# A change to a kernel

A Trainium2 kernel in Tile. Each change is traced through the code before it is run; then its result is given, and at the end why.

## The inputs

From the reference program:

~~~python
D_MODEL = 1024
BATCH = 1
SEQ = 512
DEPTH = 2
GRID_W = 64
CTX_LEN = 256
N_EVEN = (DEPTH + 1) // 2
N_ODD = DEPTH // 2
MLA_HEADS = 8
MLA_Q_RANK = 384
MLA_KV_RANK = 256
MLA_NOPE = 64
MLA_ROPE = 32
MLA_V = 64
MLA_QK = MLA_NOPE + MLA_ROPE
GQA_HEADS = 8
GQA_KV_HEADS = 2
GQA_DIM = 64
EVEN_SPLITS = (MLA_Q_RANK, MLA_KV_RANK, MLA_ROPE, GQA_HEADS * GQA_DIM,
               GQA_KV_HEADS * GQA_DIM, GQA_KV_HEADS * GQA_DIM)
EVEN_IN = sum(EVEN_SPLITS)
EVEN_MIX = MLA_HEADS * MLA_V + GQA_HEADS * GQA_DIM
MLSTM_HEADS = 8
MLSTM_QK = 64
MLSTM_V = 128
MLSTM_CONV = 3
MLSTM_CHUNK = 64
ODD_SPLITS = (2 * MLSTM_HEADS * MLSTM_QK, MLSTM_HEADS * MLSTM_V, MLSTM_HEADS * MLSTM_V, 4 * MLSTM_HEADS)
ODD_IN = sum(ODD_SPLITS)
D_FF = 2816
FFN_CONV = 3
Q_BLOCK = 128
ROPE_THETA = 10000.0
EPS = 1e-6
CHUNK = 64
N_A_LAYERS = DEPTH // 2
N_B_LAYERS = DEPTH - N_A_LAYERS
D_RNN = D_MODEL
N_LRU_BLOCKS = 8
LRU_BLOCK = D_RNN // N_LRU_BLOCKS
CONV_WIDTH = 4
LRU_C = 8.0
N_HEADS = 8
def setup_inputs(seed=0):
    out = dict(first_inputs(seed))
    for name, value in second_inputs(seed + 1).items():
        if name != "x":
            out[name + "_2"] = value
    return out
def setup_inputs(seed=0):
    import zlib
    import numpy as np
    out = dict(_drawn_inputs(seed))
    spreads = {}
    factors = {'norm1_g': 3.262,
     'ffn_conv_b': 7.068,
     'mla_qa_g': 8.0,
     'mla_kva_g': 7.062,
     'mla_q_g': 8.0,
     'mla_k_g': 8.0,
     'gqa_q_g': 8.0,
     'gqa_k_g': 8.0,
     'ml_conv_b': 7.579,
     'ml_out_g': 2.991,
     'ffn1_norm_2': 4.966,
     'ffn2_norm_2': 5.804,
     'mix_norm_2': 3.497,
     'rec_b_a_2': 8.0,
     'rec_b_x_2': 8.0,
     'kv_norm_2': 4.44,
     'k_norm_2': 8.0,
     'q_norm_2': 8.0,
     'lambda_q1_2': 6.787,
     'lambda_q2_2': 12.041,
     'sub_norm_2': 131.707}
    for name, (base, spread) in spreads.items():
        noise = np.random.default_rng([zlib.crc32(name.encode()), seed]).standard_normal(out[name].shape)
        drawn = base * np.exp(spread * noise) if base else spread * noise
        out[name] = __import__('jax').numpy.asarray(drawn.astype(out[name].dtype))
    for name, factor in factors.items():
        out[name] = (out[name] * factor).astype(out[name].dtype)
    return out
~~~

## The kernel

This version passes the check below. Parts that the changes do not touch are left out, as marked.

~~~python
import math
from contextlib import ExitStack
import numpy as np
import concourse.bacc as _bacc
import concourse.bass as bass
import concourse.tile as tile
from concourse import mybir
from concourse.bass_utils import run_bass_kernel_spmd
from concourse.masks import make_identity
F32 = mybir.dt.float32
F32R = mybir.dt.float32r
AF = mybir.ActivationFunctionType
# ... lines 13 to 16 left out
P = 128
D = 1024
NK = 8
T = 512
TC = 256
TT = T + TC
# ... lines 23 to 37 left out
class Stream:
    def __init__(self, nc, pool, nst, nhl):
        self.nc, self.pool, self.nst, self.nhl = nc, pool, nst, nhl
        self.req, self.i, self.nd, self.ns = [], 0, 0, 0
        self.st, self.hl = {}, {}
    def add(self, key, ap, raw=False):
        self.req.append((key, ap, raw))
    def _dma(self, j):
        ap = self.req[j][1]
        a, b = ap.shape[1], ap.shape[2]
        t = self.pool.tile([P, 1024], F32, tag="ws", bufs=self.nst, name=f"ws{j}")
# ... lines 49 to 51 left out
    def _split(self, j):
        t, a, b = self.st.pop(j)
        n = a * b
        if self.req[j][2]:
            self.hl[j] = t[:, :n].rearrange("p (a b) -> p a b", b=b)
            return
        h = self.pool.tile([P, 1024], F32R, tag="wh", bufs=self.nhl, name=f"wh{j}")
        l = self.pool.tile([P, 1024], F32R, tag="wl", bufs=self.nhl, name=f"wl{j}")
        self.nc.scalar.activation(h[:, :n], t[:, :n], AF.Copy)
        self.nc.vector.tensor_tensor(l[:, :n], t[:, :n], h[:, :n], ALU.subtract)
        self.hl[j] = tuple(z[:, :n].rearrange("p (a b) -> p a b", b=b) for z in (h, l))
    def spare(self, tag):
        self.nsp = getattr(self, "nsp", 0) + 1
        return self.pool.tile([P, 1024], F32, tag=tag, bufs=self.nhl, name=f"sp{self.nsp}")
# ... lines 66 to 79 left out
    def get(self, key, held=0):
        i = self.i
        assert self.req[i][0] == key, (self.req[i][0], key)
        self.i += 1
        self.advance(i, held)
        return self.hl.pop(i)
class Kernel:
    def __init__(self, tc, I, es):
        self.tc, self.nc, self.I, self.es = tc, tc.nc, I, es
        nc = self.nc
        self.cp = es.enter_context(tc.tile_pool(name="cp", bufs=1))
        self.wp = es.enter_context(tc.tile_pool(name="wp", bufs=1))
        self.tp = es.enter_context(tc.tile_pool(name="tp", bufs=1))
        self.uid = 0
        self.ps2 = es.enter_context(tc.tile_pool(name="ps2", bufs=1, space=PSUM))
        self.psx, self.nd = None, 0
        self.psum()
        es.callback(lambda: self.psx.close())
        self.dp = es.enter_context(tc.tile_pool(name="dp", bufs=1, space=DRAM))
        self.ws = Stream(nc, self.wp, 3, 4)
        self.ada_plan, self.ada_run = [], []
    def nm(self, s="t"):
        self.uid += 1
        return f"{s}_{self.uid}"
    def pool(self, name, side=None):
        s = ExitStack()
        p = s.enter_context(self.tc.tile_pool(name=name, bufs=1, side=side))
        return s, p
    def psum(self, **bufs):
        if self.psx is not None:
            self.psx.close()
# ... lines 111 to 119 left out
    def mps(self):
        return self.bank("M")
# ... lines 122 to 131 left out
    def vectors(self):
# ... lines 133 to 138 left out
        for name, n in VECS:
            self.vo[name] = o
            ap = self.I[name]
            k = len(ap.shape)
# ... lines 143 to 164 left out
    def vcols(self, first):
        nc = self.nc
        for t, c0, n in self.vgroups[:1] if first else self.vgroups[1:]:
            q = self.mps()
# ... lines 169 to 173 left out
    def mm3(self, out, w, k, x, sl, start, stop, nk):
        nc = self.nc
        wh, wl = w
        xh, xl = x
        nc.tensor.matmul(out, wh, xh[:, k, sl], start=start, stop=False)
        nc.tensor.matmul(out, wh, xl[:, k, sl], start=False, stop=False)
        nc.tensor.matmul(out, wl, xh[:, k, sl], start=False, stop=stop)
# ... lines 181 to 188 left out
    def fm(self, outs, w, x, nk=NK, k0=0, kw=0, first=True, last=True):
        nc = self.nc
        wh, wl = w
        xh, xl = x
        for k in range(nk):
            a = first and k == 0
            z = last and k == nk - 1
            for o, s in outs:
                nc.tensor.matmul(o, wh[:, kw + k], xh[:, k0 + k, s], start=a, stop=False)
            for o, s in outs:
                nc.tensor.matmul(o, wh[:, kw + k], xl[:, k0 + k, s], start=False, stop=False)
            for o, s in outs:
                nc.tensor.matmul(o, wl[:, kw + k], xh[:, k0 + k, s], start=False, stop=z)
    def sq_acc(self, acc, x, n, last):
        nc = self.nc
        if n == 0:
            nc.scalar.activation(acc, x, AF.Square)
            return
        t = self.tmp(T, tag="sq")
        nt = x.shape[-1]
        nc.scalar.activation(t[:, :nt], x, AF.Square)
        (nc.vector if last else nc.gpsimd).tensor_tensor(acc, acc, t[:, :nt], ALU.add)
    def rcols(self, acc, nt, eps=EPS, dim=D):
        nc = self.nc
        q = self.mps()
        for t in range(nt):
            nc.tensor.matmul(q[:, 2 * t:2 * t + 2], acc[:, t * P:(t + 1) * P], self.ones[:, :2],
# ... lines 216 to 228 left out
    def rbcast(self, d, nt, out):
        q = self.mps()
# ... lines 231 to 238 left out
    def deferred(self, gname, g0, eps=EPS):
# ... lines 240 to 243 left out
        d.acc = self.p512.tile([P, T], F32, tag="acc", bufs=1, name=self.nm("acc"))
        d.rB = None
        return d
    def feed(self, d, n, stats=True):
        g = self.v(d.g[0], d.g[1] + n)
        self.split(d.x[0][:, n], d.x[1][:, n], self.xT[:, n], scale=g)
        if stats:
            self.sq_acc(d.acc, self.xT[:, n], n, n == NK - 1)
    def stat1(self, d):
# ... lines 253 to 255 left out
        d.r = self.rcols(d.acc, 4, d.eps)
# ... lines 257 to 261 left out
        for gi, (m0, nm) in enumerate(GROUPS):
# ... lines 263 to 269 left out
        m0, nm = GROUPS[gi]
        for n in range(NK):
            self.ws.add((key, "d", gi, n), colblock(wd[m0 * P:(m0 + nm) * P], n * P))
    def down512(self, key, gi, hs, scale, on_x=None):
        nc = self.nc
        m0, nm = GROUPS[gi]
        for n in range(NK):
            wh, wl = self.ws.get((key, "d", gi, n))
            q = self.mps()
            for k in range(nm):
                hh, hl = hs[m0 + k]
                nc.tensor.matmul(q, wh[:, k], hh[:, :T], start=k == 0, stop=False)
                nc.tensor.matmul(q, wh[:, k], hl[:, :T], start=False, stop=False)
                nc.tensor.matmul(q, wl[:, k], hh[:, :T], start=False, stop=k == nm - 1)
# ... lines 284 to 286 left out
            if on_x is not None and gi == 3:
                on_x(n)
    def htiles(self, w=T):
        n = 8 if w == T else 7
        return (self.hp.tile([P, w], F32R, tag="hh", bufs=n, name=self.nm("hh")),
                self.hp.tile([P, w], F32R, tag="hl", bufs=n, name=self.nm("hl")))
    def swiglu(self, key, d, on_x):
        nc = self.nc
        hs = {}
        sl = slice(0, T)
        for gi, (m0, nm) in enumerate(GROUPS):
            for m in range(m0, m0 + nm):
                q = self.dbl()
                w = self.ws.get((key, "g", m))
                self.fm([(q[:, 0], sl)], w, d.x)
                if d.rB is None:
                    self.stat1(d)
                w = self.ws.get((key, "u", m))
                self.fm([(q[:, 1], sl)], w, d.x)
# ... lines 306 to 316 left out
        self.down512(key, 3, hs, 0.5, on_x)
# ... lines 318 to 321 left out
    def nat(self, key, nreq, x, tiles, outs, off=0, hooks={}, ada=0):
        nc = self.nc
        xh, xl = x
        for j in range(nreq):
            if j in hooks:
                hooks[j]()
            wh, wl = self.ws.get((key, j))
            kc = wh.shape[1]
            for kk in range(kc):
                k = j * kc + kk
                a, z = k == 0, (j == nreq - 1 and kk == kc - 1)
                for t, o in zip(tiles, outs):
                    s = slice(t * P, (t + 1) * P)
                    nc.tensor.matmul(o, xh[:, off + k, s], wh[:, kk], start=a, stop=False)
                    nc.tensor.matmul(o, xh[:, off + k, s], wl[:, kk], start=False, stop=False)
                    nc.tensor.matmul(o, xl[:, off + k, s], wh[:, kk], start=False, stop=z)
            self.ada(ada)
    def plan_nat(self, key, w, c0, n, kc, hooks={}, ada=0):
        nk = w.shape[0] // P
# ... lines 341 to 345 left out
    def rec_consts(self):
# ... lines 347 to 349 left out
        y, w, s, s2, acc, e = t
# ... lines 351 to 358 left out
        nc.vector.memset(acc, 1.0 / 17)
        for k in (15, 13, 11, 9, 7, 5, 3, 1):
            nc.vector.tensor_tensor(acc, acc, s2, ALU.mult)
            nc.vector.tensor_scalar(acc, acc, 1.0 / k, None, ALU.add)
        nc.vector.tensor_tensor(acc, acc, s, ALU.mult)
        nc.vector.tensor_scalar(y, y, 0.0, None, ALU.max)
        nc.vector.scalar_tensor_tensor(acc, acc, 2.0, y, ALU.mult, ALU.add)
        nc.vector.tensor_scalar(w, acc, 4.0, None, ALU.mult)
        nc.vector.tensor_scalar(s, acc, -8.0, None, ALU.mult)
        self.sp4, self.sp8 = w, s
    def plan_rec(self):
        I, ws = self.I, self.ws
# ... lines 371 to 389 left out
    def wout_k(self, key, x, k):
# ... lines 391 to 393 left out
        if k % 2 == 0:
            self.ww = self.ws.get((key, 0, k // 2))
        wh, wl = (w[:, k % 2] for w in self.ww)
        xh, xl = x
        for n in range(4):
            s = slice(n * P, (n + 1) * P)
            nc.tensor.matmul(self.wo[n], wh[:, s], xh[:, k], start=k == 0, stop=False)
            nc.tensor.matmul(self.wo[n], wh[:, s], xl[:, k], start=False, stop=False)
            nc.tensor.matmul(self.wo[n], wl[:, s], xh[:, k], start=False, stop=k == NK - 1)
    def wout_end(self, key, x, evac):
        for n in range(4):
            evac(n, self.wo[n])
        for n in range(4, NK):
            q = self.mps()
            self.fm([(q, slice(0, T))], self.ws.get((key, n)), x)
            evac(n, q)
    def rec(self, d, on_x):
        nc, tc = self.nc, self.tc
        es, rp = self.pool("rp", "right")
        sl = slice(0, T)
        R = rp.tile([P, NK, T], F32, name="R")
        X = rp.tile([P, NK, T], F32, name="X")
        def gates(m):
            w = (self.ws.get(("ra", m)), self.ws.get(("rx", m), 1))
            q = self.dbl()
            for i in range(2):
                self.fm([(q[:, i], sl)], w[i], self.rx_hl[m % 2], nk=1)
            nc.scalar.activation(R[:, m], q[:, 0], AF.Sigmoid, bias=self.v("rec_b_a_2", m))
            g = self.tmp(T, tag="tb")
            nc.scalar.activation(g, q[:, 1], AF.Sigmoid, bias=self.v("rec_b_x_2", m))
# ... lines 424 to 427 left out
        for m in range(NK):
            w = self.ws.get(("rr", m))
            q = self.dbl()
            self.fm([(q[:, 0], sl)], w, d.x)
# ... lines 432 to 459 left out
        for m in range(NK):
            w = self.ws.get(("rg", m))
            q = self.dbl()
            self.fm([(q[:, 0], sl)], w, d.x)
# ... lines 464 to 467 left out
        hl = self.acts512()
        for m in range(NK):
            nc.scalar.activation(R[:, m], R[:, m], AF.Sqrt)
        for m in range(NK):
# ... lines 472 to 476 left out
            self.split(hl[0][:, m], hl[1][:, m], X[:, m])
        def evac(n, q):
            nc.vector.tensor_tensor(self.xT[:, n], q, self.xT[:, n], ALU.add)
            on_x(n)
        for k in range(NK):
            self.wout_k("ro", hl, k)
        self.wout_end("ro", hl, evac)
        es.close()
# ... lines 485 to 494 left out
    def rope_gain(self, tabs, gain, blocks):
        nc = self.nc
        C, S = tabs
        nt, n = C.shape[1], C.shape[2]
# ... lines 499 to 508 left out
    def rope(self, out, src, C, S, blocks, tag, out2=None):
        nc = self.nc
        h, n = src.shape[1], src.shape[2]
# ... lines 512 to 532 left out
        I = self.I
# ... lines 534 to 540 left out
    def kv(self, d):
        nc, I = self.nc, self.I
        es, kp = self.pool("kp", "right")
# ... lines 544 to 571 left out
        es.close()
    def lam_consts(self):
        nc, cp, I = self.nc, self.cp, self.I
        v = cp.tile([P, 4, 64], F32, name="lamv")
        for i, n in enumerate(("lambda_q1_2", "lambda_k1_2", "lambda_q2_2", "lambda_k2_2")):
            ap = I[n]
            if len(ap.shape) == 2:
# ... lines 579 to 602 left out
        I = self.I
# ... lines 604 to 613 left out
    def hn_bcast(self, d):
        d["rB"] = q = self.mps()
        self.nc.tensor.matmul(q, self.ones, d.pop("dg")[:, :T], start=True, stop=True)
    def diff(self, d, on_x):
        nc, I = self.nc, self.I
        p5 = self.p512
        es, ap = self.pool("ap", "right")
# ... lines 621 to 629 left out
        def load_v(h):
            V[h] = ap.tile([P, 4, P], F32, tag="dv", bufs=2, name=self.nm("dv"))
            nc.sync.dma_start(V[h], self.Vd[:, h * P:(h + 1) * P].rearrange("(t p) e -> p t e", p=P))
        def load(h):
            kn[h] = ap.tile([P, 4, 2, 2, 64], F32, tag="kn", bufs=2, name=self.nm("kn"))
            nc.sync.dma_start(kn[h], self.Kd[:, 2 * h:2 * h + 2].rearrange("(t p) c u e -> p t c u e", p=P))
        for h in range(2):
            load(h)
            load_v(h)
# ... lines 639 to 665 left out
        hl = self.acts512()
        units = [(h, i) for h in range(8) for i in range(4)]
        U = [dict(W=(i + 1) * P) for h, i in units]
# ... lines 669 to 706 left out
        def PV(u):
# ... lines 708 to 712 left out
            if i == 3 and h + 2 < 8:
                load_v(h + 2)
# ... lines 715 to 729 left out
        def preT(u):
            h, p = (u + 5) // 4, (u + 5) % 4
            if h < 8 and p < 3:
                U[u]["pre"] = piece(h, p, self.bank("B"))
                if p == 2 and h + 2 < 8:
                    load(h + 2)
        def preH(u):
            for src, hi, lo in U[u].get("pre", ()):
# ... lines 738 to 757 left out
        def n5h(h):
            nc.scalar.activation(hl[0][:, h], st[h]["f"], AF.Copy, scale=g)
        def n5l(h):
            nc.vector.scalar_tensor_tensor(hl[1][:, h], st[h].pop("f"), g, hl[0][:, h].bitcast(F32), ALU.mult,
# ... lines 762 to 764 left out
        def first(p):
            for src, hi, lo in piece(0, p, self.mps()):
# ... lines 767 to 789 left out
        load(2)
# ... lines 791 to 800 left out
        self.pipeline(len(units), ((3, Cp), (1, preH), (8, last(n5h)), (0, X), (1, R), (1, preL), (8, last(n5l)),
                                   (5, Ev), (5, last(n1)), (6, last(n2)), (7, last(n3)), (0, bg),
                                   (-1, S_), (0, preT), (7, last(n4)), (2, Tr), (4, PV)),
                      lambda i: self.wout_k("wo", hl, i) if i < NK - 1 else None)
        self.psum()
        def evac(n, q):
            nc.vector.tensor_tensor(self.xT[:, n], q, self.xT[:, n], ALU.add)
            on_x(n)
        self.wout_k("wo", hl, NK - 1)
        self.wout_end("wo", hl, evac)
        es.close()
# ... lines 812 to 835 left out
    def ada(self, n, flush=True):
        nc = self.nc
        for i in range(n):
# ... lines 839 to 841 left out
            if j == 0:
                self.ada_q = self.mps()
            q = self.ada_q
            w = self.ws.get(("ada", layer, piece, h, j))
# ... lines 846 to 855 left out
    def ada_flush(self):
        nc = self.nc
        for layer, piece, h, row in self.pending:
            q = self.mps()
# ... lines 860 to 874 left out
    def parts(self, ctx):
        r = [(0, slice(0, T), self.xT)]
        if ctx:
            r.append((1, slice(T, TT), self.cT))
        return r
    def mod_sq(self, acc, n, ctx):
        nc = self.nc
        for who, s, x in self.parts(ctx):
            if n == 0:
                nc.scalar.activation(acc[:, s], x[:, n], AF.Square)
            else:
                w = s.stop - s.start
                t = self.tmp(T, tag="sq")
                nc.scalar.activation(t[:, :w], x[:, n], AF.Square)
                (nc.vector if n == NK - 1 else nc.gpsimd).tensor_tensor(acc[:, s], acc[:, s], t[:, :w], ALU.add)
    def mod_rB(self, pool, acc, ctx):
        nt = 6 if ctx else 4
        r = self.rcols(acc, nt)
# ... lines 893 to 916 left out
        I = self.I
        wu, wd = I["ffn_w_up"][layer], I["ffn_w_down"][layer]
        for gi, (m0, nm) in enumerate(GROUPS):
# ... lines 920 to 932 left out
    def cffn(self, layer, x, ctx, on_x):
        nc = self.nc
        hs = {}
        lat, cs = slice(0, T), slice(T, TT)
        W = TT if ctx else T
        key = ("cf", layer)
        for gi, (m0, nm) in enumerate(GROUPS):
            for m in range(m0, m0 + nm):
                q = self.dbl()
                c = self.mps() if ctx else None
                for i, kk in enumerate(("cg", "cu")):
                    outs = [(q[:, i], lat)]
                    if ctx:
                        outs.append((c[:, i * TC:(i + 1) * TC], cs))
                    self.fm(outs, self.ws.get((kk, layer, m)), x)
# ... lines 948 to 950 left out
                self.conv3(a[:, lat], q[:, 0], cw, cb, T)
# ... lines 952 to 954 left out
                nc.vector.tensor_tensor(a[:, lat], a[:, lat], q[:, 1], ALU.mult)
# ... lines 956 to 959 left out
                if m == m0 and gi:
                    self.cdown(layer, gi - 1, hs, ctx, on_x)
                if m % 4 == 2:
                    self.ada(4)
        self.cdown(layer, 3, hs, ctx, on_x)
    def cdown(self, layer, gi, hs, ctx, on_x):
        nc = self.nc
        m0, nm = GROUPS[gi]
        for n in range(NK):
            wh, wl = self.ws.get((("cf", layer), "d", gi, n))
            q = self.dbl()
            outs = [(q[:, 0], slice(0, T))]
            if ctx:
                outs.append((q[:, 1, :TC], slice(T, TT)))
            for k in range(nm):
                for i, (w, h) in enumerate(((wh, 0), (wh, 1), (wl, 0))):
# ... lines 976 to 980 left out
            if gi == 3:
                on_x(n)
    def x_tile(self, t):
        I = self.I
# ... lines 985 to 1015 left out
    def start_half(self, x, raw, h):
# ... lines 1017 to 1019 left out
        s = slice(4 * h, 4 * h + 4)
# ... lines 1021 to 1023 left out
        def affine(i):
# ... lines 1025 to 1027 left out
            for who, c in ((0, slice(0, 4)), (1, slice(4, 6))):
# ... lines 1029 to 1034 left out
        I = self.I
# ... lines 1036 to 1071 left out
    def attn(self):
        nc, I = self.nc, self.I
        esC, pC = self.pool("attC", "right")
        scM = pC.tile([P, 6, 8], F32, name="scM")
        kr6 = pC.tile([P, 6, 32], F32, name="kr6")
        esO, pO = self.pool("attO", "right")
        O = pO.tile([P, 6, D], F32, name="attO")
        esG, pG = self.pool("attG", "right")
# ... lines 1080 to 1083 left out
        esD, pD = self.pool("attD", "right")
        Kd = pD.tile([P, 6, 2, 2, 64], F32, name="gkd")
        esM, pM = self.pool("attM", "right")
        M = pM.tile([P, 6, 384], F32, name="rawM")
        es7, p7 = self.pool("p7", "left")
# ... lines 1089 to 1159 left out
        es7.close()
        esL, pL = self.pool("attL", "left")
        lh = pL.tile([P, 5, TT], F32R, name="lath")
        ll = pL.tile([P, 5, TT], F32R, name="latl")
        esg, pg = self.pool("attg", "left")
        kh = pg.tile([P, 2, TT], F32R, name="gkh")
        kl = pg.tile([P, 2, TT], F32R, name="gkl")
# ... lines 1167 to 1172 left out
        esM.close()
        for c in range(2):
# ... lines 1175 to 1177 left out
            self.split(kh[:, c], kl[:, c], b[:, :TT])
            self.ada(2)
        esD.close()
# ... lines 1181 to 1184 left out
        def prep_g(h, i, b):
# ... lines 1186 to 1189 left out
            if i == 0:
                qs = pg.tile([P, 2, TT], F32R, tag="qs", bufs=2, name=self.nm("qs"))
# ... lines 1192 to 1198 left out
            for c in range(2):
                o = slice(t0 * P, t1 * P)
# ... lines 1201 to 1213 left out
        def scores_g(h, t, b, c0, c1):
            a, g = st[h]["q"][:, t * P:(t + 1) * P], h // 4
            nc.tensor.matmul(b[:, c0:c1], a, kh[:, g, c0:c1], start=True, stop=False)
            nc.tensor.matmul(b[:, c0:c1], a, kl[:, g, c0:c1], start=False, stop=True)
# ... lines 1218 to 1228 left out
        def scores_m(h, t, b, c0, c1):
            (qh, kh_), (ql, kl_) = ((z[:, 0], z[:, 1]) for z in st[8 + h]["qk"])
            ts_ = slice(t * P, (t + 1) * P)
# ... lines 1232 to 1235 left out
        def run(prep, scores, value, sc, c0):
            self.psum(A=2, B=1, V=1)
            esW, pW = self.pool(self.nm("attW"), "left")
# ... lines 1239 to 1298 left out
            def preH(u):
                for src, dst, *g in U[u].get("pre", ()):
# ... lines 1301 to 1314 left out
            esW.close()
            self.psum()
        run(prep_g, scores_g, lambda h, j: G2[:, j, 128 + h // 4 * 64:192 + h // 4 * 64], scG, 512)
        esg.close()
        esG.close()
        esN, pN = self.pool("attN", "right")
        Q = pN.tile([P, 6, 8, 96], F32, name="mq")
        K = pN.tile([P, 6, 8, 96], F32, name="mk")
        V = pN.tile([P, 6, 8, 64], F32, name="mv")
        w = [self.ws.get(("aq", k), k) for k in range(3)]
        late = None
        for t in range(6):
            b = self.dbl()
            bf = b.rearrange("p a b -> p (a b)")
            s = slice(t * P, (t + 1) * P)
            for k in range(3):
                wh, wl = w[k][0][:, 0], w[k][1][:, 0]
                for c0, c1 in ((0, 512), (512, 768)):
                    o = bf[:, c0:c1]
                    nc.tensor.matmul(o, lh[:, k, s], wh[:, c0:c1], start=k == 0, stop=False)
                    nc.tensor.matmul(o, lh[:, k, s], wl[:, c0:c1], start=False, stop=False)
                    nc.tensor.matmul(o, ll[:, k, s], wh[:, c0:c1], start=False, stop=k == 2)
# ... lines 1337 to 1352 left out
        w = [self.ws.get(("ak", k), k) for k in range(2)]
        late = None
        for t in range(6):
            b = self.dbl()
            s = slice(t * P, (t + 1) * P)
            for k in range(2):
                wh, wl = w[k][0][:, 0], w[k][1][:, 0]
                for i in range(2):
                    cs = slice(i * 512, (i + 1) * 512)
                    nc.tensor.matmul(b[:, i], lh[:, 3 + k, s], wh[:, cs], start=k == 0, stop=False)
                    nc.tensor.matmul(b[:, i], lh[:, 3 + k, s], wl[:, cs], start=False, stop=False)
                    nc.tensor.matmul(b[:, i], ll[:, 3 + k, s], wh[:, cs], start=False, stop=k == 1)
# ... lines 1365 to 1391 left out
        esL.close()
        esm, pm = self.pool("attm", "right")
        run(prep_m, scores_m, lambda h, j: V[:, j, h], scM, 0)
        esm.close()
        esN.close()
        self.O = O
        return esO, esC
    def attn_out(self, esO, openx, px):
        nc = self.nc
        openx()
        eh, ph = self.pool("aoh", "left")
        xh = ph.tile([P, NK, TT], F32R, name="aoxh")
        xl = ph.tile([P, NK, TT], F32R, name="aoxl")
        for t in range(6):
# ... lines 1406 to 1408 left out
            o = slice(t * P, (t + 1) * P)
            self.split(xh[:, :, o], xl[:, :, o], b.rearrange("p (n q) -> p n q", q=P))
        for e in esO:
            e.close()
        for n in range(NK):
            wh, wl = self.ws.get(("ao", n))
            q = self.dbl() if n else self.bank("D")
            outs = ((q[:, 0], slice(0, T)), (q[:, 1, :TC], slice(T, TT)))
            self.fm(outs, (wh, wl), (xh, xl))
# ... lines 1418 to 1421 left out
            px(n)
        eh.close()
    def load_x1(self):
        nc = self.nc
        for t in range(6):
            w = self.ws.get(("x1", t))[:, 0]
# ... lines 1428 to 1430 left out
            o = self.xT[:, :, t * P:(t + 1) * P] if t < 4 else self.cT[:, :, (t - 4) * P:(t - 3) * P]
            qv = q.rearrange("p (n s) -> p n s", s=P)
            if t % 2:
                nc.vector.tensor_copy(o, qv)
            else:
                nc.scalar.activation(o, qv, AF.Copy)
    def plan_mlstm(self, ada=()):
        I, ws = self.I, self.ws
        self.ada_jobs(*((1, p) for p in ada))
        w = I["ml_w_in"][0]
        ws.add(("mg",), colblock(w, 3072, 32))
        for c in (4, 5, 6, 7, 0, 1, 2, 3):
            ws.add(("mqk", c), colblock(w, c * P))
        for h in range(2):
            self.plan_nat(("mv", h), w, 1024 + h * 512, 512, 2, ada=2)
        for c in range(8):
            ws.add(("mo", c), colblock(w, 2048 + c * P))
        self.plan_wout("mw", I["ml_w_out"][0])
    def ml_gates(self, x, pg):
        nc, I = self.nc, self.I
        R = 40
        st = []
        w = self.ws.get(("mg",))
        for i in range(2):
            g = pg.tile([P, 8, 104], F32R, name=f"mgw{i}")
            nc.scalar.activation(g, self.ones.unsqueeze(1)[:, :, 0:104].to_broadcast([P, 8, 104]), AF.Copy, scale=0.0)
            for r, c in ((0, 8), (32, 24), (64, 0), (96, 16)):
                nc.scalar.activation(g[:, :, r:r + 8], w[i][:, :, c:c + 8].bitcast(F32), AF.Copy)
            st.append(g)
        q = self.dbl()
        self.fm([(q[0:104, 0], slice(0, T)), (q[0:104, 1, :TC], slice(T, TT))], st, x)
        bias = pg.tile([P, 2], F32, name="mgb")
        nc.vector.memset(bias, 0.0)
        gb = I["ml_gate_b"][0]
        for col, r, c in ((0, 0, 8), (0, 32, 24), (1, 0, 0), (1, 32, 16)):
            nc.gpsimd.dma_start(bias[r:r + 8, col:col + 1], gb[c:c + 8].unsqueeze(1))
        qf = q.rearrange("p a b -> p (a b)")
        f, i, e, F, U = (pg.tile([R, TT], F32, name=f"mg{k}") for k in "fieFU")
        nc.scalar.activation(f, qf[0:R, :TT], AF.Identity, bias=bias[0:R, 0:1])
        nc.scalar.activation(i, qf[64:64 + R, :TT], AF.Copy)
        nc.vector.tensor_scalar(i, i, bias[0:R, 1:2], None, ALU.add)
        nc.vector.scalar_tensor_tensor(e, f, -1.0, f, ALU.mult, ALU.max)
        nc.scalar.activation(e, e, AF.Exp, scale=-1.0)
        nc.scalar.activation(e, e, AF.Ln, bias=1.0)
        nc.vector.scalar_tensor_tensor(f, f, 0.0, e, ALU.min, ALU.subtract)
        z = pg.tile([R, T], F32, name="mgz")
        nc.vector.memset(z, 0.0)
        nc.vector.memset(F, 0.0)
        rows = ((slice(0, 8), 1), (slice(32, 40), -1))
        for r, d in rows:
            for c0, n in ((0, T), (T, TC)):
                sl = slice(c0, c0 + n)
                nc.vector.tensor_tensor_scan(F[r, sl][:, ::d], f[r, sl][:, ::d], z[r, :n], 0.0, ALU.add, ALU.add)
        tot, m0 = pg.tile([R, 1], F32, name="mgt"), pg.tile([R, 1], F32, name="mgm0")
        nc.vector.memset(tot, 0.0)
        nc.vector.tensor_copy(tot[0:8], F[0:8, TT - 1:TT])
        nc.vector.tensor_copy(tot[32:40], F[32:40, T:T + 1])
        nc.vector.tensor_tensor(U, i, F, ALU.subtract)
        nc.vector.tensor_scalar(U[:, T:], U[:, T:], tot, None, ALU.add)
        nc.vector.tensor_reduce(m0, U[:, T:], AX.X, ALU.max)
        nc.vector.tensor_tensor(m0, m0, tot, ALU.max)
        R4 = pg.tile([P, T], F32, name="mgR4")
        nc.vector.memset(R4, 0.0)
        for r, d in rows:
            nc.vector.tensor_tensor_scan(R4[r][:, ::d], z[r], U[r, 0:T][:, ::d], m0[r], ALU.add, ALU.max)
        nc.vector.tensor_tensor(R4[64:64 + R], R4[0:R], F[:, 0:T], ALU.add)
        self.Ud = self.dp.tile([2, 8, TT], F32, name="Ud")
        nc.gpsimd.dma_start(self.Ud[0, :, 0:TC], U[0:8, T:])
        nc.gpsimd.dma_start(self.Ud[0, :, TC:], U[0:8, 0:T])
        nc.gpsimd.dma_start(self.Ud[1, :, 0:T], U[32:40, 0:T])
        nc.gpsimd.dma_start(self.Ud[1, :, T:], U[32:40, T:])
        return R4
    def ml_cols(self, R4, pool):
        nc = self.nc
        b = self.mps()
        for t in range(4):
            nc.tensor.transpose(b[:, t * P:(t + 1) * P], R4[:, t * P:(t + 1) * P], self.ident)
        bv = b.rearrange("p (t r) -> p t r", r=P)
        self.nM = pool.tile([P, 4, 40], F32, name="mlnM")
# ... lines 1510 to 1530 stand in the diff
            W = T
            if isk:
                self.conv3(a[:, cs], q[:, 1, :TC], cw, cb, TC)
                W = TT
            nc.scalar.activation(a[:, :W], a[:, :W], AF.Silu)
            if isk:
                nc.gpsimd.dma_start(self.kd[c - 4, :, TC:], a[:, lat])
# ... lines 1538 to 1544 stand in the diff
            for t in range(6):
                v = pi.tile([P, 512], F32, tag="mvn", bufs=2, name=self.nm("mvn"))
                if t % 2:
                    nc.vector.tensor_copy(v, o[t])
                else:
# ... lines 1550 to 1585 stand in the diff
            s["so"] = til([P, T], "mos", 2)
            nc.sync.dma_start(s["so"], self.od[h])
        def masks(h):
            s = st[h]
            s["dm"] = dm = dms[h % 2].rearrange("p (d j s) -> p d j s", d=2, s=P)
            for d, (c0, sg) in enumerate(((TC, 1), (0, -1))):
                nc.gpsimd.affine_select(dm[:, d], s["U"][:, d, c0:c0 + T].rearrange("p (j s) -> p j s", s=P),
                                        pattern=[[0, 4], [-sg, P]], compare_op=ALU.is_ge, fill=-1e30, base=0,
# ... lines 1594 to 1607 stand in the diff
            nc.vector.tensor_tensor(s["q"][64:128], s.pop("qf"), s["q"][0:64], ALU.subtract)
        def S_(u):
            h, j = units[u]
            s = st[h]
            U[u]["s"] = b = self.bank("D").rearrange("p a b -> p (a b)")
            a = s["q"][:, j * P:(j + 1) * P]
            for k in (slice(0, T), slice(T, TT)):
                nc.tensor.matmul(b[:, k], a, s["kh"][:, k], start=True, stop=False)
                nc.tensor.matmul(b[:, k], a, s["kl"][:, k], start=False, stop=True)
        def decay(u):
            h, j = units[u]
            d, E, dm = U[u], st[h]["U"], st[h]["dm"]
            e = til([P, 1152], "mE", 5)
            c, Wf = d["c"], d["Wf"]
            d["f"], d["b"] = f, b = e[:, :Wf], e[:, Wf:Wf + d["Wb"]]
            bf, bb = self.nM[:, j, h:h + 1], self.nM[:, j, 32 + h:33 + h]
            nc.scalar.activation(f[:, :c], E[:, 0, :c], AF.Exp, bias=bf)
            nc.scalar.activation(f[:, c:], dm[:, 0, j], AF.Exp, bias=bf)
            nc.scalar.activation(b[:, :P], dm[:, 1, j], AF.Exp, bias=bb)
            nc.scalar.activation(b[:, P:], E[:, 1, P * (j + 1):], AF.Exp, bias=bb)
        def M(u):
            h, j = units[u]
            d = U[u]
            q, f, b = d.pop("s"), d["f"], d["b"]
            den = til([P, 4], "mden", 3)
            n = d["Wb"] - TC
            for i, (o, c) in enumerate(((b[:, n:], slice(0, TC)), (b[:, :n], slice(d["c"], TT)), (f, slice(0, d["Wf"])))):
                nc.vector.scalar_tensor_tensor(o, q[:, c], 0.125, o, ALU.mult, ALU.mult, accum_out=den[:, 2 - i:3 - i])
            nc.vector.tensor_tensor(den[:, 1:2], den[:, 1:2], den[:, 2:3], ALU.add)
            den = den[:, 0:2]
            d["r"] = r = self.tmp(2, tag="mb", bufs=3)
            nc.vector.scalar_tensor_tensor(r, den, -1.0, den, ALU.mult, ALU.max)
            nc.vector.tensor_tensor(r, r, self.em[:, j, h:h + 33:32], ALU.max)
            nc.vector.reciprocal(r, r)
        def R(u):
            d = U[u]
            r, f, b, c, Wb = d.pop("r"), d["f"], d["b"], d["c"], d["Wb"]
            nc.gpsimd.tensor_scalar(f, f, r[:, 0:1], 1.0, ALU.mult, ALU.mult)
            nc.gpsimd.tensor_scalar(b, b, r[:, 1:2], 1.0, ALU.mult, ALU.mult)
            nc.gpsimd.tensor_tensor(f[:, c:], f[:, c:], b[:, :P], ALU.add)
            nc.gpsimd.tensor_tensor(f[:, :TC], f[:, :TC], b[:, Wb - TC:], ALU.add)
        def Tr(u):
            h, j = units[u]
            f, b = U[u].pop("f"), U[u].pop("b")
            U[u]["t"] = q = self.bank("T").rearrange("p a b -> p (a b)")
            for t in range(6):
                src = f[:, t * P:(t + 1) * P] if t <= j + 2 else b[:, (t - j - 2) * P:(t - j - 1) * P]
                nc.tensor.transpose(q[:, t * P:(t + 1) * P], src, self.ident)
        def CpA(u):
            U[u]["p"] = p = til([P, TT], "mP", 2)
            nc.scalar.activation(p, U[u].pop("t")[:, :TT], AF.Copy)
        def PV(u):
            h, j = units[u]
            U[u]["o"] = q = self.bank("V")[:, 0:P]
            p = U[u].pop("p")
            for t in range(6):
                nc.tensor.matmul(q, p[:, t * P:(t + 1) * P], st[h]["v"][:, t], start=t == 0, stop=t == 5)
        def Ev(u):
            h, j = units[u]
            s, o = st[h], U[u].pop("o")
            if j == 0:
                s["O"], s["ss"] = til([P, 4, P], "mO", 2), til([P, 4], "mss", 2)
            nc.scalar.activation(s["O"][:, j], o, AF.Copy)
            nc.scalar.activation(self.tmp(T, tag="sq")[:, :P], o, AF.Square, accum_out=s["ss"][:, j:j + 1])
        def n2(h):
            ss = st[h].pop("ss")
            st[h]["r"] = r = self.tmp(8, tag="rh")
            self.powm(r[:, :4], ss[:, :4], 1.0 / P, EPS, 4)
        def n3(h):
            O = st[h]["O"]
            nc.vector.tensor_tensor(O, O, st[h].pop("r")[:, :4].unsqueeze(2).to_broadcast([P, 4, P]), ALU.mult)
        def n4(h):
            st[h]["f"] = b = self.bank("B")
            O = st[h].pop("O")
            for t in range(4):
                nc.tensor.transpose(b[:, t * P:(t + 1) * P], O[:, t], self.ident)
        def n5(h):
            st[h]["t"] = t = self.tmp(T, tag="tb")
            nc.vector.scalar_tensor_tensor(t, st[h].pop("f"), self.v("ml_out_g", h), st[h].pop("so"), ALU.mult, ALU.mult)
        def n6h(h):
            nc.scalar.activation(hl[0][:, h], st[h]["t"], AF.Copy)
        def n6l(h):
            nc.vector.tensor_tensor(hl[1][:, h], st[h].pop("t"), hl[0][:, h], ALU.subtract)
        def at(k, f, dh=0):
# ... lines 1692 to 1708 stand in the diff
        self.pipeline(len(units), ((3, CpA), (4, Ev), (-2, decay), (0, at(0, keysH, 1)), (0, at(1, queriesH, 1)),
                                   (10, last(n6h)), (5, last(n2)), (0, M), (0, at(1, keysL, 1)),
                                   (0, at(2, queriesL, 1)), (8, last(n3)), (12, last(n6l)), (1, R),
                                   (0, at(1, masks, 1)), (9, last(n4)), (-1, S_), (2, Tr), (3, PV), (9, last(n5)),
                                   (0, at(2, load, 2)), (3, at(3, load_v, 2)), (4, last(load_o))),
                      lambda i: self.wout_k("mw", hl, min(i, 6)) if i < 6 or i == 8 else None)
        self.psum()
        def evac(n, q):
            nc.vector.scalar_tensor_tensor(self.xT[:, n], q, self.mod(1, 2, n, 0), self.xT[:, n], ALU.mult, ALU.add)
            on_x(n)
# ... lines 1719 to 1724 stand in the diff
        def plan_sw(key, f, layer):
            self.plan_swiglu(key, I[f % "gate"][layer], I[f % "up"][layer], I[f % "down"][layer])
        self.plan_start()
        self.plan_attn()
        self.ada_jobs((0, 5))
        self.plan_ada(8)
        self.plan_cffn(0, ada=((1, 1), (1, 0)))
        self.ada_jobs((1, 2))
        self.plan_ada(8)
        self.plan_mlstm(ada=(4, 3))
        self.ada_jobs((1, 5))
        self.plan_ada(8)
        self.plan_cffn(1)
        plan_sw("a", f1, 0)
        self.plan_rec()
        plan_sw("b", f2, 0)
        self.plan_kv()
        plan_sw("c", f1, 1)
        self.plan_diff()
        plan_sw("d", f2, 1)
        self.vectors()
        esO = self.attn()
        def openx():
            self.px = es.enter_context(tc.tile_pool(name="px", bufs=1))
            self.xT = self.px.tile([P, NK, T], F32, name="xT")
            self.esc, pc = self.pool("pc", "left")
            self.cT = pc.tile([P, NK, TC], F32, name="cT")
            self.acc = pc.tile([P, TT], F32, name="accm")
        self.attn_out(esO, openx, lambda n: self.mod_sq(self.acc, n, True))
        es7, p7 = self.pool("p7b", "right")
        x7 = (p7.tile([P, NK, TT], F32R, name="x7h"), p7.tile([P, NK, TT], F32R, name="x7l"))
        esh, self.hp = self.pool("hp0", "right")
        self.mod_norm(x7, 0, 4, 3, "norm2_g", True)
        self.cffn(0, x7, True, lambda n: self.mod_sq(self.acc, n, True))
# ... lines 1759 to 1768 stand in the diff
            f()
            eh.close()
        x5 = self.acts512()
        self.mod_norm(x5, 1, 4, 3, "norm2_g", False)
        d = self.deferred("ffn1_norm_2", 0)
        ffn(lambda: self.cffn(1, x5, False, lambda n: self.feed(d, n)))
        self.rec_consts()
        self.lam_consts()
        d2 = self.deferred("mix_norm_2", 0)
        ffn(lambda: self.swiglu("a", d, lambda n: self.feed(d2, n)))
        d3 = self.deferred("ffn2_norm_2", 0)
        self.rec(d2, lambda n: self.feed(d3, n))
        d4 = self.deferred("kv_norm_2", 0)
        d5 = self.deferred("ffn1_norm_2", 8)
        d5.acc = d4.acc
        def both(n):
            self.feed(d4, n)
            self.feed(d5, n, False)
        ffn(lambda: self.swiglu("b", d3, both))
        self.kv(d4)
        d5.r, d5.dg = d4.r, None
        d6 = self.deferred("mix_norm_2", 8)
        ffn(lambda: self.swiglu("c", d5, lambda n: self.feed(d6, n)))
        d7 = self.deferred("ffn2_norm_2", 8)
        self.diff(d6, lambda n: self.feed(d7, n))
        ffn(lambda: self.swiglu("d", d7, None))
        for t in range(4):
            for h in range(2):
                q = self.mps()
                for n in range(4):
                    nc.tensor.transpose(q[:, n * P:(n + 1) * P], self.xT[:, h * 4 + n, t * P:(t + 1) * P], self.ident)
                o = self.tmp(T, tag="ta" if h else "tb")
                if h:
                    nc.vector.tensor_copy(o, q)
                else:
                    nc.scalar.activation(o, q, AF.Copy)
                nc.sync.dma_start(out[0, t * P:(t + 1) * P, h * T:(h + 1) * T], o)
    def mod_norm(self, x, layer, psc, psh, gname, ctx):
        self.ada(4, False)
        nt = 6 if ctx else 4
        a = self.scale_cols(layer, psc, gname, f"a{layer}{psc}")
        r = self.rcols(self.acc, nt)
        d = self.tmp(TT, tag="diag", bufs=1)
        dv = d[:, :nt * P].rearrange("p (t q) -> p t q", q=P)
        self.nc.vector.tensor_tensor(dv, self.ident.unsqueeze(1).to_broadcast([P, nt, P]),
                                     r[:, :nt].unsqueeze(2).to_broadcast([P, nt, P]), ALU.mult)
        self.ada(4, False)
        rB = self.mod_rB2(d, ctx)
        for n in range(NK):
            self.mod_chunk(x, n, rB, a, layer, psh, ctx)
        self.ada_flush()
    def mod_rB2(self, d, ctx):
        nc = self.nc
        q = self.dbl()
        rB = self.tmp(TT, tag="ca", bufs=3)
        nc.tensor.matmul(q[:, 0], self.ones, d[:, :T], start=True, stop=True)
        nc.scalar.activation(rB[:, :T], q[:, 0], AF.Copy)
        if ctx:
            nc.tensor.matmul(q[:, 1, :TC], self.ones, d[:, T:TT], start=True, stop=True)
            nc.scalar.activation(rB[:, T:], q[:, 1, :TC], AF.Copy)
        return rB
def inv_freq(k, n):
    return (10000.0 ** (-k.astype(np.float64) / n)).astype(np.float32)
def cos_sin(ang, sg):
    a = ang.astype(np.float64)
    return np.cos(a).astype(np.float32), (np.sin(a) * sg).astype(np.float32)
def axial(n_tokens, rot):
    rows = n_tokens // 64
    row = np.repeat(np.arange(rows), 64).astype(np.float32)
    col = np.tile(np.arange(64), rows).astype(np.float32)
    nf = rot // 4
    inv = inv_freq(np.arange(nf), nf)
    ar, ac = row[:, None] * inv, col[:, None] * inv
    return cos_sin(np.concatenate([ar, ar, ac, ac], axis=-1), np.concatenate([-np.ones(nf), np.ones(nf)] * 2))
def const_inputs():
    ang = np.arange(T, dtype=np.float32)[:, None] * inv_freq(np.arange(0, 64, 2), 64)[None, :]
    c2, s2 = cos_sin(np.concatenate([ang, ang], axis=-1), np.concatenate([-np.ones(32), np.ones(32)]))
    c32, s32 = axial(T, 32)
    c64, s64 = axial(T, 64)
    return {"rope2_c": c2, "rope2_s": s2, "rope32_c": c32, "rope32_s": s32, "rope64_c": c64, "rope64_s": s64}
# ... lines 1849 to 1856 left out
def build(tc, I, out):
    with ExitStack() as es:
        k = Kernel(tc, I, es)
        with tc.manual_schedule():
            k.main(out)
def kernel(**inputs):
# ... lines 1863 to 1866 left out
    for n, a in data.items():
        arrays[f"in_{n}_dram"] = a
        aps[n] = nc.dram_tensor(f"in_{n}_dram", a.shape, mybir.dt.from_np(a.dtype), kind="ExternalInput").ap()
# ... lines 1870 to 1874 left out
~~~

## The check

Each version is built for the chip and then run in the instruction-level simulator with its race detector on. The run must end, and the outputs must be finite and agree with the reference within bounds. A version can fail by a data race, a semaphore race, a deadlock, NaN or inf, wrong values, a read of memory that it has not written, or a refusal by the build. The simulator fills memory that was never written with NaN and refuses most reads of bytes that still belong to an earlier tile. Tile gives a tile its slot at its first write; tiles of one tag take their slots in the order in which the code first writes them, while other ready work may be reordered; a deadlock over slots is found when the kernel is built. The race detector takes semaphore waits and drains, with what follows from them, as order. Queue order serves between TensorE's matmuls and transposes, except in the row-tile case below; on another engine it does not order a compute instruction's write after an earlier compute instruction's read, whatever the distance. It also counts as data races, when nothing orders them, two engines on one PSUM bank and 32-partition quadrant, reads included; two matmuls from different row tiles of one tiling mode into one bank and quadrant; and two Pool instructions in which different Q7 cores both read or both write the same 16 partitions, the cores being counted from each operand's start partition. A wait on an engine's compute instruction covers its earlier compute instructions. Most reads of SBUF or PSUM bytes last written under another tensor's name are refused, padding included.

## Change 1, to the kernel above

~~~diff
--- before.py
+++ after.py
@@ -1510,21 +1510,22 @@
         self.em = pool.tile([P, 4, 40], F32, name="mlem")
         nc.vector.tensor_scalar(self.nM, bv[:, :, 0:40], -1.0, None, ALU.mult)
         nc.scalar.activation(self.em, bv[:, :, 64:104], AF.Exp, scale=-1.0)
-    def ml_in(self, x, es7):
+    def ml_in(self, x, es7, on_x):
         nc, I = self.nc, self.I
         es, pi = self.pool("mli", "right")
+        esg, pg = self.pool("mlg", "right")
         self.qd = self.dp.tile([4, P, T], F32, name="mqd")
         self.kd = self.dp.tile([4, P, TT], F32, name="mkd")
         self.vd = self.dp.tile([TT, D], F32, name="mvd")
         self.od = self.dp.tile([8, P, T], F32, name="mod")
         lat, cs = slice(0, T), slice(T, TT)
-        R4 = self.ml_gates(x, pi)
+        R4 = self.ml_gates(x, pg)
         for c in (4, 5, 6, 7, 0, 1, 2, 3):
             isk = c >= 4
             q = self.dbl()
             outs = [(q[:, 0], lat)] + ([(q[:, 1, :TC], cs)] if isk else [])
             self.fm(outs, self.ws.get(("mqk", c)), x)
-            a = pi.tile([P, TT], F32, tag="mca", bufs=2, name=self.nm("mca"))
+            a = pg.tile([P, TT], F32, tag="mca", bufs=2, name=self.nm("mca"))
             cw = [self.v("ml_conv_w", j * 8 + c) for j in range(3)]
             cb = self.v("ml_conv_b", c)
             self.conv3(a[:, lat], q[:, 0], cw, cb, T)
@@ -1538,7 +1539,9 @@
                 nc.gpsimd.dma_start(self.kd[c - 4, :, 0:TC], a[:, cs])
             else:
                 nc.gpsimd.dma_start(self.qd[c], a[:, :W])
-        self.ml_cols(R4, self.px)
+            if c == 5:
+                self.ml_cols(R4, self.px)
+        esg.close()
         for h in range(2):
             o = self.six()
             self.nat(("mv", h), 4, x, range(6), o, ada=2)
@@ -1550,36 +1553,28 @@
                     nc.scalar.activation(v, o[t], AF.Copy)
                 r = (t + 2) % 6 * P
                 nc.gpsimd.dma_start(self.vd[r:r + P, h * 512:(h + 1) * 512], v)
-        for c in range(8):
-            q = self.mps()
-            self.fm([(q, lat)], self.ws.get(("mo", c)), x)
-            v = pi.tile([P, 512], F32, tag="mvn", bufs=2, name=self.nm("mo"))
-            nc.scalar.activation(v, q, AF.Sigmoid)
-            nc.gpsimd.dma_start(self.od[c], v)
-        es.close()
-        es7.close()
-    def ml_heads(self, on_x):
-        nc = self.nc
-        es, mp = self.pool("mlh", "right")
-        hl = (mp.tile([P, NK, T], F32R, name="mhlh"), mp.tile([P, NK, T], F32R, name="mhll"))
+        self.ml_heads(x, es, pi, es7, on_x)
+    def ml_heads(self, x, esi, pi, es7, on_x):
+        nc = self.nc
+        esp, pp = self.pool("mlp", "left")
         st = [dict() for h in range(8)]
         units = [(h, j) for h in range(8) for j in range(4)]
         U = [dict(c=TC + P * j, Wf=TC + P * (j + 1), Wb=P * (4 - j) + TC) for h, j in units]
-        def til(shape, tag, bufs, dt=F32):
-            return mp.tile(shape, dt, tag=tag, bufs=bufs, name=self.nm(tag))
+        def til(shape, tag, bufs, dt=F32, pool=None):
+            return (pool or mp).tile(shape, dt, tag=tag, bufs=bufs, name=self.nm(tag))
         def load(h):
             s = st[h]
             c, r = h // 2, (h % 2) * 64
-            s["U"] = til([P, 2, TT], "mU", 2)
+            s["U"] = til([P, 2, TT], "mU", 2, pool=pp)
             nc.sync.dma_start(s["U"], self.Ud[:, h, :].partition_broadcast(P))
             s["kf"] = self.tmp(TT, tag="ca", bufs=3)
             for u in range(2):
                 nc.sync.dma_start(s["kf"][u * 64:u * 64 + 64], self.kd[c, r:r + 64])
-            s["qf"] = til([64, T], "mqf", 1)
+            s["qf"] = til([64, T], "mqf", 1, pool=pp)
             nc.sync.dma_start(s["qf"], self.qd[c, r:r + 64])
         def load_v(h):
             s = st[h]
-            s["v"] = til([P, 6, P], "mv", 2)
+            s["v"] = til([P, 6, P], "mv", 2, pool=pp)
             nc.sync.dma_start(s["v"], self.vd[:, h * P:(h + 1) * P].rearrange("(t p) d -> p t d", p=P))
         def load_o(h):
             s = st[h]
@@ -1594,14 +1589,14 @@
                                         channel_multiplier=sg)
         def keysH(h):
             s = st[h]
-            s["kh"], s["kl"] = til([P, TT], "mkh", 2, F32R), til([P, TT], "mkl", 2, F32R)
+            s["kh"], s["kl"] = til([P, TT], "mkh", 2, F32R, pp), til([P, TT], "mkl", 2, F32R, pp)
             nc.scalar.activation(s["kh"], s["kf"], AF.Copy)
         def keysL(h):
             s = st[h]
             nc.vector.tensor_tensor(s["kl"], s.pop("kf"), s["kh"], ALU.subtract)
         def queriesH(h):
             s = st[h]
-            s["q"] = til([P, T], "mqs", 2, F32R)
+            s["q"] = til([P, T], "mqs", 2, F32R, pp)
             nc.scalar.activation(s["q"][0:64], s["qf"], AF.Copy)
         def queriesL(h):
             s = st[h]
@@ -1692,17 +1687,25 @@
             return lambda u: f(units[u][0] + dh) if units[u][1] == k and units[u][0] + dh < 8 else None
         def last(f):
             return at(3, f)
+        ahead = {0: lambda: (load(0), load_v(0)), 4: lambda: (keysH(0), keysL(0)),
+                 5: lambda: (queriesH(0), queriesL(0)), 6: lambda: (load(1), load_v(1))}
+        for c in range(8):
+            q = self.mps()
+            w = self.ws.get(("mo", c))
+            if c in ahead:
+                ahead[c]()
+            if c == 7:
+                dms = [self.ws.spare(t) for t in ("wh", "wl")]
+                masks(0)
+            self.fm([(q, slice(0, T))], w, x)
+            v = pi.tile([P, 512], F32, tag="mvn", bufs=2, name=self.nm("mo"))
+            nc.scalar.activation(v, q, AF.Sigmoid)
+            nc.gpsimd.dma_start(self.od[c], v)
+        esi.close()
+        es7.close()
         self.psum(T=1, V=1, B=1)
-        dms = [self.ws.spare(t) for t in ("wh", "wl")]
-        load(0)
-        load_v(0)
-        load(1)
-        load_v(1)
-        masks(0)
-        keysH(0)
-        queriesH(0)
-        keysL(0)
-        queriesL(0)
+        es, mp = self.pool("mlh", "right")
+        hl = (mp.tile([P, NK, T], F32R, name="mhlh"), mp.tile([P, NK, T], F32R, name="mhll"))
         decay(0)
         decay(1)
         S_(0)
@@ -1719,6 +1722,7 @@
         self.wout_k("mw", hl, NK - 1)
         self.wout_end("mw", hl, evac)
         es.close()
+        esp.close()
     def main(self, out):
         nc, tc, es, I = self.nc, self.tc, self.es, self.I
         f1, f2 = "ffn1_w_%s_2", "ffn2_w_%s_2"
@@ -1759,10 +1763,9 @@
         esh.close()
         self.mod_norm(x7, 1, 1, 0, "norm1_g", True)
         self.sel_consts()
-        self.ml_in(x7, es7)
         self.esc.close()
         self.acc = self.px.tile([P, T], F32, name="accm")
-        self.ml_heads(lambda n: self.mod_sq(self.acc, n, False))
+        self.ml_in(x7, es7, lambda n: self.mod_sq(self.acc, n, False))
         self.p512 = es.enter_context(tc.tile_pool(name="p512", bufs=1))
         def ffn(f):
             eh, self.hp = self.pool(self.nm("hp"), "right")
~~~

### Trace

1. The hunks, in order.
 - `ml_in` gains `on_x`. A pool `mlg` (right, above `mli`) takes the gate tiles and `mca`.
 - `ml_cols` moves to just after chunk `c == 5`, using one `mps()` bank. `esg.close()` follows the chunk loop.
 - The `mo` loop leaves `ml_in`. `ml_heads` takes `x, esi, pi, es7` and opens `mlp` (left).
 - `til` gains `pool=None`. Tags `mU`, `mqf`, `mv`, `mkh`, `mkl`, `mqs` go to `pp`.
 - The `mo` loop reappears in `ml_heads`, with head 0 and 1 preparation mixed in through `ahead`, plus the spares and `masks(0)` at c = 7. `mlh` and `hl` open after it.
 - `esp.close()` is added. In `main`, `esc.close()` and the new `accm` come before `ml_in`.

2. Names and closures. Does anything touch `mp` before `self.pool("mlh", "right")`? The early calls are `load`, `load_v`, `keysH`, `keysL`, `queriesH`, `queriesL` and `masks`. The first two pass `pool=pp`; `keysH` and `queriesH` pass `pp` as the fifth argument; the L functions and `masks` allocate nothing. `load_o`, `decay`, `M`, `CpA` and `Ev` use the default pool and run only after `mp` exists. `dms` is bound at c = 7, before `masks(0)` on the next line. `hl` is read only from `n6h` onward. All names are bound in time.

3. Pool nesting. Right side: p7b, mli, mlg. `esg` closes first, then `esi`, then `es7`; then `mlh` opens. hp0 was closed by `esh.close()`. Left side: px, pc, with pc closed before `ml_in`; then mlp opens, and closes after `mlh` has closed. `p512` opens afterwards. Each side closes last-in first-out.

4. Is anything in pc still wanted? `cT` and the old `acc` are read by `mod_norm(x7, 1, 1, 0, ...)`, traced before `esc.close()`. The printed lines of `ml_in`, `ml_gates` and `ml_cols` read `x7`, constants and their own tiles. The new `accm` [P, 512] is first touched by `mod_sq` at n = 0, whose Square activation writes `acc[:, 0:512]` in full; later n add to it. No read precedes that write.

5. Gate tiles. `R4` lives in `mlg` and its last reader is `ml_cols`, now in the loop's second trip (order 4, 5, 6, ...), ahead of `esg.close()`. `nM` and `em` go to px, which outlives everything here. `mca` tiles are read by DMAs into `kd` and `qd`; closing the pool leaves Tile's releases dependent on those accessors. The `mps()` bank in `ml_cols` is a separate tile from the `dbl()` pair, and its transposes followed by a VectorE and a ScalarE read are tracked per bank. Closed.

6. Space. mlp per partition: mU 12288, mqf 2048, mv 6144, mkh 6144, mkl 6144, mqs 4096, in all 36864 bytes. In the projection loop it stands beside x7 (49152) and mvn (4096), giving 90112. In the pipeline mlp stands with hl 32768, mE 23040, mP 6144, mO 4096, mos 4096 and small tiles, above 107000, which is what the old mlh held already. The gate phase has the old mli sum, and pc's 11264 bytes are gone from it. No peak grows.

7. The `mo` loop by hand.
 - c = 0: `get(mo,0)`, then `load(0)` and `load_v(0)`. These read `Ud`, `kd[0]`, `qd[0]` and `vd`, all written by DMAs traced earlier. Does `vd` cover all six 128-row blocks? `r = (t + 2) % 6 * P` runs 256, 384, 512, 640, 0, 128 for both halves; it is complete.
 - c = 4: `keysH(0)` fills mkh and `keysL(0)` fills mkl from `kf`, whose two 64-partition halves were both loaded.
 - c = 5: `queriesH(0)` writes rows 0-63 and `queriesL(0)` rows 64-127 of mqs.
 - c = 6: `load(1)` needs the single mqf slot, last read by `queriesL(0)` one trip before. The old order loaded head 1 before that reader, so this is the easier order. mU and mv have two slots each; `kf` takes another of three `ca` slots.
 - c = 7: spares and `masks(0)`.

8. Can the spare deadlock? It is first written before `self.fm([(q, slice(0, T))], w, x)` of mo7, which still holds a wh slot. `advance` is left out, so the look-ahead is not visible. If mo7 and three later tiles filled all four slots, the Pool `affine_select` would wait for mo7's matmuls. Those wait for an M bank, freed by an earlier Sigmoid, which needs an mvn slot, freed by an `od` DMA issued by gpsimd before `masks(0)`. No edge returns to the mask. The old listing likewise wrote qf of head 1 ahead of the reader that frees its slot, so a slot freed by later-traced work is not a cycle by itself. If a slot is free, there is no wait. The number of wh and wl tiles requested before the spares is the same in both versions; the wl spare is still first written by `masks(1)` in the pipeline. No cycle is visible.

9. `masks(0)` operands. `affine_select` reads SBUF `U` and writes SBUF `dm`, with no PSUM operand, as the Trainium skill's PSUM page demands of GpSimd. It covers all of 2 x 4 x 128 = 1024 columns over two d values. `decay(0)` on ScalarE reads it later under the same tile.

10. DMA reads of DRAM tiles. The DMA page of the Trainium skill says that queue placement does not order a DMA reading what another wrote; the completion semaphore must be waited for. `kd`, `vd`, `Ud` and `od` are `dp.tile` objects, so Tile emits these waits, even across gpsimd and sync. `load_o` for head h comes in the pipeline, after all eight `od` writes are traced.

11. PSUM. During the loop only `mps()` is used, in the default layout; the preparation uses no bank. `self.psum(T=1, V=1, B=1)` follows the loop, before `decay(0)` and `S_(0)`. The weight-request order (mqk, mv, mo, mw) matches `plan_mlstm`, so the assertion in `get` holds.

12. Weighing. No fault was met. The riskiest new access is the spare's early write by `masks(0)` while mo7 is still held; it is closed by the earlier gpsimd `od` DMAs and by the matmuls not depending on the mask. Next is the early closing of pc, closed by `mod_norm` being traced before it. What remains unseen is `advance`. The forecast is a pass.

Verdict before the run: it passes the check (chance of passing: 87 in 100).

### Result

The version passed the check.

## Why change 1 passed

A near version deadlocked:

~~~text
DeadlockException: Deadlock detected!
Tile mqf_1440_11884 (needed by I-11885, InstDMACopy from kernel.py::1574) is waiting for a slot of tag 'mqf' of pool 'mlp' (bufs=1); all of that tag's slots are held by mqf_1434_11841.
If the tiles on a line above must be live at the same time, raise bufs= for their tag or give some of them another tag.
  line 1874, in kernel: with tile.TileContext(nc) as tc:
~~~

From that version to this one:

~~~diff
--- before.py
+++ after.py
@@ -1688,6 +1688,6 @@
         def last(f):
             return at(3, f)
-        ahead = {0: lambda: (load(0), load_v(0)), 1: lambda: (load(1), load_v(1)),
-                 4: lambda: (keysH(0), keysL(0)), 5: lambda: (queriesH(0), queriesL(0))}
+        ahead = {0: lambda: (load(0), load_v(0)), 4: lambda: (keysH(0), keysL(0)),
+                 5: lambda: (queriesH(0), queriesL(0)), 6: lambda: (load(1), load_v(1))}
         for c in range(8):
             q = self.mps()
~~~

The `mqf` slot was the tightest point: `til([64, T], "mqf", 1, pool=pp)` gives one buffer, so `load(1)` cannot write its tile until `queriesH(0)` and `queriesL(0)` have read head 0's. The passing version runs them at `5: lambda: (queriesH(0), queriesL(0))` and places `load(1)` at key 6, so its DMA waits only for work already issued.

The near version put `load(1)` at key 1. Its message names that DMA: `mqf_1440_11884` waits for the slot held by `mqf_1434_11841`.

Late readers alone are not the fault. The kernel before the change also called `load(1)` ahead of `queriesH(0)`, but no `mo` chunk stood between them. In the near version the readers follow the Sigmoids of chunks 1 to 4, hence those chunks' matmuls and weights. Likely a weight DMA queues behind the blocked `nc.sync.dma_start(s["qf"], ...)`, closing the cycle; the lines of `Stream` that issue weight DMAs are left out. The one-slot rule comes from the code and the message.

On a chip. No chip run of this version is shown, and a pass in the simulator leaves that open.

The trace in hindsight. The forecast was right. Step 7 decided it: `load(1)` at c = 6 needs the `mqf` slot, "last read by `queriesL(0)` one trip before". Step 6's sums recount to 36864, 90112 and 107008 bytes. Step 8 rested partly on the left-out `advance`, as it said; the pass settles its doubt over the early spare. The near version adds what step 8's remark on later-traced readers left open: with projection work in between, the same single slot does deadlock.

To carry over. When loads are moved ahead into a loop that also consumes streamed weights, check for each single-buffer tag that the earlier tile's readers are issued before the next write of that tag, and list what stands between them.
